# A change to a kernel

A Trainium2 kernel in raw Bass. Each change is traced through the code before it is run; then its result is given, and at the end why.

## The inputs

From the reference program:

~~~python
D_MODEL = 1024
BATCH = 1
SEQ = 256
DEPTH = 2
D_FF = 2816
A_HEADS = 8
A_KV_HEADS = 2
A_HEAD_DIM = 64
WINDOW = 128
A_BLOCK = 128
B_HEADS = 4
B_KEY_DIM = 128
B_VAL_DIM = 128
B_CHUNK = 64
C_HEADS = 16
C_Q_RANK = 256
C_KV_RANK = 256
C_NOPE = 64
C_ROPE = 32
C_V = 64
C_QBLOCK = 128
ROPE_THETA = 10000.0
LN_EPS = 1e-5
RMS_EPS = 1e-6
DEEPNORM_ALPHA = (2 * DEPTH) ** 0.25
DEEPNORM_BETA = (8 * DEPTH) ** -0.25
N_EVEN = (DEPTH + 1) // 2
N_ODD = DEPTH // 2
N_SUB = 3
A_Q_W = A_HEADS * A_HEAD_DIM
A_KV_W = A_KV_HEADS * A_HEAD_DIM
B_K_W = B_HEADS * B_KEY_DIM
B_V_W = B_HEADS * B_VAL_DIM
HYB_SPLITS = (A_Q_W, A_KV_W, A_KV_W, B_K_W, B_K_W, B_K_W, B_V_W, B_V_W)
HYB_IN = sum(HYB_SPLITS)
HYB_OUT = A_Q_W + B_V_W
MLA_DOWN = C_Q_RANK + C_KV_RANK + C_ROPE
F32 = jnp.float32
kernel_name = 'hybrid_swa_hgrn2_mla_macaron_deepnorm_adaln'
_drawn_inputs = setup_inputs
def setup_inputs(seed: int = 0) -> dict:
    key = jax.random.key(seed)
    ks = jax.random.split(key, 24)
    nrm = lambda k, shape, s: jax.random.normal(k, shape, F32) * s
    d = D_MODEL
    return {
        'x': nrm(ks[0], (BATCH, SEQ, d), 1.0),
        'c': nrm(ks[1], (BATCH, d), 1.0),
        'positions': jnp.broadcast_to(jnp.arange(SEQ, dtype=jnp.int32), (BATCH, SEQ)),
        'ada_w': nrm(ks[2], (DEPTH, d, N_SUB * 3 * d), 0.1 * d ** -0.5),
        'ada_b': nrm(ks[3], (DEPTH, N_SUB * 3 * d), 0.01),
        'ln_g': 1.0 + nrm(ks[4], (DEPTH, N_SUB, d), 0.01),
        'ln_b': nrm(ks[5], (DEPTH, N_SUB, d), 0.01),
        'ffn_w_gate': nrm(ks[6], (DEPTH, 2, d, D_FF), d ** -0.5),
        'ffn_w_up': nrm(ks[7], (DEPTH, 2, d, D_FF), d ** -0.5),
        'ffn_w_down': nrm(ks[8], (DEPTH, 2, D_FF, d), DEEPNORM_BETA * D_FF ** -0.5),
        'hyb_w_in': nrm(ks[9], (N_EVEN, d, HYB_IN), d ** -0.5),
        'hyb_w_out': nrm(ks[10], (N_EVEN, HYB_OUT, d), DEEPNORM_BETA * HYB_OUT ** -0.5),
        'attn_sink': nrm(ks[11], (N_EVEN, A_HEADS), 0.5),
        'hgrn_lb_logits': nrm(ks[12], (DEPTH + 1, B_K_W), 0.1),
        'hgrn_norm_w': 1.0 + nrm(ks[13], (N_EVEN, B_HEADS, B_VAL_DIM), 0.01),
        'mla_w_down': nrm(ks[14], (N_ODD, d, MLA_DOWN), d ** -0.5),
        'mla_q_norm': 1.0 + nrm(ks[15], (N_ODD, C_Q_RANK), 0.01),
        'mla_kv_norm': 1.0 + nrm(ks[16], (N_ODD, C_KV_RANK), 0.01),
        'mla_w_uq': nrm(ks[17], (N_ODD, C_Q_RANK, C_HEADS * (C_NOPE + C_ROPE)), C_Q_RANK ** -0.5),
        'mla_w_ukv': nrm(ks[18], (N_ODD, C_KV_RANK, C_HEADS * (C_NOPE + C_V)), C_KV_RANK ** -0.5),
        'mla_w_out': nrm(ks[19], (N_ODD, C_HEADS * C_V, d), DEEPNORM_BETA * (C_HEADS * C_V) ** -0.5),
    }
def setup_inputs(seed=0):
    import zlib
    import numpy as np
    out = dict(_drawn_inputs(seed))
    spreads = {}
    factors = {'ada_b': 6.899,
     'attn_sink': 8.0,
     'hgrn_lb_logits': 8.0,
     'hgrn_norm_w': 8.0,
     'mla_q_norm': 8.0,
     'mla_kv_norm': 8.0}
    for name, (base, spread) in spreads.items():
        noise = np.random.default_rng([zlib.crc32(name.encode()), seed]).standard_normal(out[name].shape)
        drawn = base * np.exp(spread * noise) if base else spread * noise
        out[name] = jnp.asarray(drawn.astype(out[name].dtype))
    for name, factor in factors.items():
        out[name] = (out[name] * factor).astype(out[name].dtype)
    return out
~~~

## The kernel

This version passes the check below. Parts that the changes do not touch are left out, as marked.

~~~python
import math
from contextlib import ExitStack
import numpy as np
import concourse.bass as bass
from concourse import mybir
F32 = mybir.dt.float32
F32R = mybir.dt.float32r
I32 = mybir.dt.int32
ALU = mybir.AluOpType
ACT = mybir.ActivationFunctionType
AX = mybir.AxisListType
P = 128
D = 1024
SEQ = 256
DFF = 2816
KD = D // P
NT = SEQ // P
CW = 256
# ... lines 19 to 25 left out
RING = 6
RAW = 3
SLOT = 2048
ADA_RING = 6
PIECES = KD * 3
HEAD = 2 * KD
def build(nc, A, out):
# ... lines 33 to 35 left out
    base = [0]
# ... lines 37 to 40 left out
    with ExitStack() as ctx:
        def sb(name, shape, dt=F32):
            return ctx.enter_context(nc.sbuf_tensor(name, shape, dt))
        def sem(name):
            return ctx.enter_context(nc.semaphore(name))
        w_raw = sb("w_raw", [P, RAW, SLOT])
        w_hi = sb("w_hi", [P, RING, SLOT], F32R)
        w_lo = sb("w_lo", [P, RING, SLOT], F32R)
        x = sb("x", [P, NT, D])
        hT_hi = sb("hT_hi", [P, KD, SEQ], F32R)
        hT_lo = sb("hT_lo", [P, KD, SEQ], F32R)
# ... lines 52 to 60 left out
        ident = sb("ident", [P, P])
        cols = sb("cols", [P, 260])
        mod_col = sb("mod_col", [P, 6 * PIECES])
        gate_col = sb("gate_col", [P, KD])
        mod_G = sb("mod_G", [P, 6, KD])
        mod_B = sb("mod_B", [P, 6, KD])
# ... lines 67 to 73 left out
        ada_raw = [arena[:, n:n + D] for n in (0, 1024, 2048, 4096, 5120, 6144)]
        cond = cols[:, 252:260]
        scratch = arena[:, 3072:4096]
        scratch2 = arena[:, 10240:11264]
        sg = arena[:, 7168:7680].rearrange("p (t n) -> p t n", t=NT)
        hid = arena[:, 7680:8192].rearrange("p (t n) -> p t n", t=NT)
# ... lines 80 to 122 left out
        m_o = sb("m_o", [P, NT, D])
# ... lines 124 to 137 left out
        banks = [ctx.enter_context(nc.psum_tensor(f"bank{i}", [P, 512], F32)) for i in range(8)]
        Y = [[banks[0], banks[1]], [banks[2], banks[3]]]
        G = [banks[4], banks[5]]
        T = [banks[6], banks[7]]
        raw_full = [sem(f"raw_full{i}") for i in range(RAW)]
        hi_ready = sem("hi_ready")
        lo_ready = [sem(f"lo_ready{i}") for i in range(RING)]
        slot_free = [sem(f"slot_free{i}") for i in range(RING)]
        ada_full = [sem(f"ada_full{i}") for i in range(ADA_RING)]
        piece_done = sem("piece_done")
        consts_in = sem("consts_in")
        cond_in = sem("cond_in")
# ... lines 150 to 162 stand in the diff
        x_in = [sem(f"x_in{t}") for t in range(NT)]
        ident_ready = sem("ident_ready")
        cond_ready = sem("cond_ready")
        first_mods = sem("first_mods")
        mods_ready = sem("mods_ready")
        gate_ready = sem("gate_ready")
        gu_done = sem("gu_done")
        silu_done = sem("silu_done")
        hid_ready = sem("hid_ready")
        hid_tr = sem("hid_tr")
# ... lines 173 to 180 left out
        n_tr = sem("n_tr")
        hf_act = sem("hf_act")
        hf_dve = sem("hf_dve")
        h_hi_ready = sem("h_hi_ready")
        h_ready = sem("h_ready")
# ... lines 186 to 240 left out
        cT_ready = sem("cT_ready")
        STAGE_PIECES = {0: (HEAD, 64), 2: (64, 100), 3: (100, 136), 5: (136, 144)}
# ... lines 243 to 258 stand in the diff
            c, t = UNITS[i]
            if i == 0 or i > 17:
                return []
            return [3 * (c + 1) + 2 if t else 3 * (c + 1)]
        def end_slots(i):
            c, t = UNITS[i]
            if i < 17:
                return [] if t else [3 * (c + 1) + 1] if i else [3, 4]
            return {17: [30, 31], 18: [32], 19: [33]}.get(i, [])
        def pieces_of(s):
            if s not in STAGE_PIECES:
# ... lines 270 to 276 stand in the diff
                counts = [0 if i in (10, 17) else 4 if i == 11 else 2 for i in range(1, 20)]
            n = {}
            for i, count in enumerate(counts):
# ... lines 280 to 289 left out
        FREES = {("proj", 3): 0, ("kT", 0): 2, ("proj", 6): 4, ("proj", 8): 6, ("A", 0): 8, ("A", 2): 10, ("A", 6): 12}
# ... lines 291 to 396 left out
        def out_banks(s, t):
            return ([banks[0], banks[5]], [banks[6], banks[7]])[t] if subs[s][0] == "hyb" else Y[t]
        def entry_banks(s, t):
            return Y[t] if subs[s][0] == "ffn" else (G[t], T[t])
# ... lines 401 to 407 stand in the diff
        block = ctx.enter_context(nc.Block())
        @block.sync
        def _(sp):
            def load(j):
                if j >= RAW:
                    sp.wait_ge(lo_ready[(j - RAW) % RING], (j - RAW) // RING + 1)
                n = slot_size(j) // 2
                for h in range(2):
                    load_half(j, h, n, raw_full[j % RAW])
            def load_half(j, h, n, full):
                sp.dma_start(w_raw[:, j % RAW, h * n:h * n + n], A["w"][j, :, h * n:h * n + n]).then_inc(full, 16)
            sp.dma_start(spare_row[0:1, :], A["c"]).then_inc(cond_in, 16)
            def ada_piece(a):
                s, n = divmod(a, PIECES)
                if a < HEAD:
                    if a >= 12:
                        piece_used(a - 12)
                    sp.dma_start(head_raw[a], A["ada_w"][s, n]).then_inc(head_full[a], 16)
                    return
                piece_used(a - ADA_RING if a - ADA_RING >= HEAD else 6 + a % ADA_RING)
                sp.dma_start(ada_raw[a % ADA_RING], A["ada_w"][s, n]).then_inc(ada_full[a % ADA_RING], 16)
            def piece_used(a):
                if a in COLUMN:
# ... lines 431 to 444 stand in the diff
                    ahead = 2 if s == last_sub else ADA_RING
                    def behind_lo(n):
                        if base[s] + n + RAW < ALL_SLOTS:
                            load(base[s] + n + RAW)
                    def behind_piece(a):
# ... lines 450 to 475 stand in the diff
                        for a in todo[:2]:
# ... lines 477 to 486 stand in the diff
                    behind_lo(34)
                else:
# ... lines 489 to 495 left out
            sp.wait_ge(x_ready, 2 * last_sub + 1)
            sp.dma_start(out[0, 0:P, :], x[:, 0, :]).then_inc(out_done, 16)
            for half in range(2):
                c = slice(half * 512, half * 512 + 512)
                sp.wait_ge(x_ready, 2 * last_sub + 2 + half)
                sp.dma_start(out[0, P:2 * P, c], x[:, 1, c]).then_inc(out_done, 16)
            sp.wait_ge(out_done, 48)
        @block.gpsimd
        def _(pool):
            step = Count(pool, pool_step)
            def gate_store(s):
                pool.wait_ge(gate_col_ready, s + 1)
                pool.dma_start(gate_dram[s].rearrange("(p j) -> p j", j=KD), gate_col[:, :]).then_inc(gate_out, 16)
# ... lines 509 to 613 left out
        def _(act):
            def split_hi(j0, parts=(0, 1)):
                if j0 >= ALL_SLOTS:
                    return
                n = slot_size(j0)
# ... lines 619 to 625 stand in the diff
                        act.wait_ge(proj_done, P0 + free_by_piece(old))
                    else:
                        act.wait_ge(slot_free[old % RING], sum(not free_by_piece(j) for j in range(old % RING, old + 1, RING)))
                if parts == (0,):
                    nc.scalar.activation(w_hi[:, j0 % RING, 0:n // 2], w_raw[:, j0 % RAW, 0:n // 2], ACT.Copy)
                    return
                nc.scalar.activation(w_hi[:, j0 % RING, 0:n], w_raw[:, j0 % RAW, 0:n], ACT.Copy).then_inc(hi_ready, 1)
            def enter(s, t):
                u = 2 * s + t
                act.wait_ge(n_tr, 2 * u + 1)
                if t == 0:
                    act.wait_ge(mods_ready, s)
                act.wait_ge(h_ready, 4 * u)
                own, other = entry_count(ENTRY_ACT, s, t), entry_count(ENTRY_DVE, s, t)
                for q in range(4):
                    if q in ENTRY_ACT[t]:
                        if q == 3:
                            act.wait_ge(n_tr, 2 * u + 2)
# ... lines 644 to 646 left out
                        mm.then_inc(hf_act, 1)
                        own += 1
                        act.wait_ge(hf_act, own)
                    else:
                        other += 1
                        act.wait_ge(hf_dve, other)
                    nc.scalar.activation(hT_hi[:, 2 * q:2 * q + 2, t * P:(t + 1) * P],
                                         scratch[:, q * 256:q * 256 + 256].rearrange("p (k n) -> p k n", k=2), ACT.Copy)\
                        .then_inc(h_hi_ready, 1)
            def attention_exp(m):
                act.wait_ge(s_max, m + 1)
                for a in range(2):
                    op = nc.scalar.activation(win_s[:, m % 2, a, :], win_s[:, m % 2, a, :], ACT.Exp,
                                              bias=neg_max[:, m % 2, a:a + 1], accum_out=den[:, m % 4, a:a + 1])
                op.then_inc(s_exp, 1)
            act.dma_start(x[:, 0, :], A["x"][0, 0:P, :]).then_inc(x_in[0], 16)
            act.wait_ge(cond_spread, 1)
            for half in range(2):
                op = nc.scalar.activation(c_row[:, half * 512:half * 512 + 512], G[half][:, :], ACT.Silu)
# ... lines 666 to 718 stand in the diff
                        if stage == "enter":
                            enter(s, 1)
                        elif stage in ("split", "hi"):
                            split_hi(base[s] + m[0], m[1:])
                        elif stage == "rot":
                            act.wait_ge(angle_ready, 1)
                            for v, half, sign in ((0, 0, 1.0), (0, 1, 1.0), (1, 0, -1.0), (1, 1, 1.0)):
                                op = nc.scalar.activation(rot[:, v, :, half * 16:half * 16 + 16], angle[:, v, :, :], ACT.Sin,
                                                          scale=sign)
                            op.then_inc(rot_ready, 1)
                        elif stage in ("kv_out", "cq_out"):
# ... lines 730 to 733 left out
                            nc.scalar.activation(c_nat[:, t, M_FIRST[v]:M_FIRST[v] + width], bank[:, 0:width], ACT.Copy)                                .then_inc(c_out, 1)
# ... lines 735 to 887 left out
        def _(dve):
            step = Count(dve, dve_step)
            def split_lo(j0, parts=(0, 1)):
                if j0 >= ALL_SLOTS:
                    return
                dve.wait_ge(hi_ready, j0 + 1)
                n = slot_size(j0)
                c = slice(parts[0] * n // 2, (parts[-1] + 1) * n // 2)
                op = nc.vector.tensor_tensor(w_lo[:, j0 % RING, c], w_raw[:, j0 % RAW, c], w_hi[:, j0 % RING, c].bitcast(F32),
                                             ALU.subtract)
                if parts[-1] == 1:
                    op.then_inc(lo_ready[j0 % RING], 1)
            def ada_piece(a):
                if a < HEAD:
                    dve.wait_ge(head_full[a], 16)
                else:
                    dve.wait_ge(ada_full[a % ADA_RING], 16 * ((a - HEAD) // ADA_RING + 1))
                raw = head_raw[a] if a < HEAD else ada_raw[a % ADA_RING]
                nc.vector.scalar_tensor_tensor(out=raw, in0=raw, scalar=1.0, in1=c_row[:, :], op0=ALU.mult, op1=ALU.mult,
                                               accum_out=mod_col[:, a:a + 1]).then_inc(piece_done, 1)
                s, n = divmod(a, PIECES)
                if s > 0 and n == HEAD - 1:
                    mods(s)
                if n == PIECES - 1:
                    gate_cols(s)
# ... lines 913 to 924 left out
            def entry_lo(s, t, q):
                dve.wait_ge(h_hi_ready, 4 * (2 * s + t) + q + 1)
                ks = slice(2 * q, 2 * q + 2)
# ... lines 928 to 950 left out
            def of_pieces(tile, s, first, count, each=1):
                return tile[:, s * PIECES + first:s * PIECES + first + (count - 1) * each + 1:each]
# ... lines 953 to 975 stand in the diff
                                                    in1=of_pieces(ada_bias, s, 1, KD, 2), op0=ALU.add, op1=ALU.add))
                step(nc.vector.tensor_tensor(mod_sh[:, :], of_pieces(mod_col, s, 0, KD, 2), of_pieces(ada_bias, s, 0, KD, 2),
                                             ALU.add))
# ... lines 979 to 983 left out
                nc.vector.tensor_tensor(mod_B[:, s, :], mod_B[:, s, :], mod_sh[:, :], ALU.add).then_inc(mods_ready, 1)
            def gate_cols(s):
# ... lines 986 to 992 left out
                nc.vector.tensor_scalar(gate_col[:, :], gate_col[:, :], 1.0, w, ALU.add, ALU.mult).then_inc(gate_col_ready, 1)
# ... lines 994 to 1233 left out
            def mla(s):
                for stage, m in mla_plan():
# ... lines 1236 to 1296 left out
                    elif stage == "qkT":
                        g, t = m
                        dve.wait_ge(qk4_tr, 2 * g + t + 1)
                        tok = slice(t * P, (t + 1) * P)
# ... lines 1301 to 1323 left out
            def out_lo(n, k0, bank, t):
                dve.wait_ge(o_hi, n + 1)
                hi = hT_hi[:, k0:k0 + 4, t * P:(t + 1) * P]
                nc.vector.tensor_tensor(hT_lo[:, k0:k0 + 4, t * P:(t + 1) * P],
                                        bank[:, :].rearrange("p (k n) -> p k n", k=4), hi.bitcast(F32),
                                        ALU.subtract).then_inc(o_ready, 1)
# ... lines 1330 to 1378 stand in the diff
                        for a in todo[:2]:
                            ada_piece(a)
# ... lines 1381 to 1392 stand in the diff
                        if s > 0 and i in (MIDDLE, MIDDLE + 1):
                            scale_shift(s, i - MIDDLE)
# ... lines 1395 to 1418 left out
        def _(pe):
# ... lines 1420 to 1426 left out
            def product(dst, a_hi, a_lo, b_hi, b_lo, start, stop, before=None):
                mm = nc.tensor.matmul(dst, a_hi, b_hi, start=start, stop=False)
                if before is not None:
                    mm.then_inc(before, 1)
                nc.tensor.matmul(dst, a_lo, b_hi, start=False, stop=False)
                return nc.tensor.matmul(dst, a_hi, b_lo, start=False, stop=stop)
            def slot_wait(j0):
                pe.wait_ge(lo_ready[j0 % RING], j0 // RING + 1)
            def freed(j0):
                return slot_free[j0 % RING]
# ... lines 1437 to 1583 left out
            def hybrid(s):
                for stage, m in hybrid_plan():
# ... lines 1586 to 1722 left out
                    elif stage == "out":
                        i, t, *q = m
# ... lines 1725 to 1778 stand in the diff
                            mm = product(G[i % 2][:, :], hT_hi[:, k, tok], hT_lo[:, k, tok],
                                         w_hi[:, j0 % RING, w], w_lo[:, j0 % RING, w], k == 0, k == KD - 1,
# ... lines 1781 to 1788 stand in the diff
                            mm = nc.tensor.transpose(T[i % 2][:, q * P:(q + 1) * P], hid[:, i % 2, q * P:(q + 1) * P],
# ... lines 1790 to 1797 stand in the diff
                                slot_wait(j0)
                        for half in halves:
# ... lines 1800 to 1807 left out
                        if halves[-1] == 1:
                            if c == NCH - 1:
                                mm.then_inc(y_ready, 1)
                            elif t == 1:
                                mm.then_inc(freed(j0), 1)
                    def second_half(i):
                        c, t = UNITS[i]
# ... lines 1815 to 1831 stand in the diff
                    turn(LAST)
                    down(LAST - 1, (1,))
# ... lines 1834 to 1841 left out
def _laid_out(inputs):
    n = DEPTH * N_SUB
    def pieces(a):
        a = a.reshape(n, 3, D, -1)
        both = np.stack([a[:, v].reshape(n, KD, P, -1) for v in range(2)], axis=2).reshape(n, HEAD, P, -1)
# ... lines 1847 to 1857 stand in the diff
    def hybrid():
        for c, width in ((512, 256), (2304, 512), (768, 512), (1280, 512), (1792, 512), (0, 512), (2816, 512)):
            yield from columns(np.asarray(inputs["hyb_w_in"])[0], c, width)
        yield from columns(np.asarray(inputs["hyb_w_out"])[0], 0, D)
    def latent():
        down, uq, ukv = (np.asarray(inputs[f"mla_w_{k}"])[0] for k in ("down", "uq", "ukv"))
        yield tiles(down[:, 256:512])
        queries = tiles(np.concatenate([down[:, 0:256], down[:, 512:544]], axis=1))
        yield queries[:, 0:7 * 288]
        yield queries[:, 7 * 288:]
        for g in range(4):
# ... lines 1869 to 1875 stand in the diff
    w = np.asarray(inputs["ada_w"]).reshape(DEPTH, D, N_SUB * 3, D).transpose(0, 2, 3, 1)
    bias = pieces(np.asarray(inputs["ada_b"])).reshape(n * PIECES, P)
# ... lines 1878 to 1885 stand in the diff
    import concourse.bacc as _bacc
    from concourse import mybir as _mybir
# ... lines 1888 to 1899 left out
~~~

## The check

Each version is built for the chip and then run in the instruction-level simulator with its race detector on. The run must end, and the outputs must be finite and agree with the reference within bounds. A version can fail by a data race, a semaphore race, a deadlock, NaN or inf, wrong values, a read of memory that it has not written, or a refusal by the build. The simulator fills memory that was never written with NaN and refuses most reads of bytes that still belong to an earlier tile.

## Change 1, to the kernel above

~~~diff
--- before.py
+++ after.py
@@ -150,13 +150,13 @@
         cond_spread = sem("cond_spread")
         cond_col = sem("cond_col")
         piece_col = sem("piece_col")
-        raw_first = [sem(f"raw_first{j}") for j in range(2)]
-        hi_first = sem("hi_first")
-        lo_first = [sem(f"lo_first{j}") for j in range(2)]
-        qf_act = sem("qf_act")
-        qf_dve = sem("qf_dve")
-        q_hi_ready = sem("q_hi_ready")
-        q_ready = sem("q_ready")
+        raw_first = [sem(f"raw_first{j}") for j in range(6)]
+        hi_half = sem("hi_half")
+        lo_half = sem("lo_half")
+        head_tr = sem("head_tr")
+        head_f = sem("head_f")
+        head_hi = sem("head_hi")
+        head_h = sem("head_h")
         head_full = [sem(f"head_full{a}") for a in range(HEAD)]
         gate_col_ready = sem("gate_col_ready")
         gate_out = sem("gate_out")
@@ -243,16 +243,33 @@
         GATES_IN = {0: (0, 1), 2: (2, 3), 3: (4,), 5: (5,)}
         UNITS = [(c, t) for c in range(NCH - 2) for t in range(NT)] + \
             [(c, t) for t in range(NT) for c in range(NCH - 2, NCH)]
+        FIRST_UNITS = [(c, t) for t in range(NT) for c in range(3)] + UNITS[6:]
+        BACK = 6
         LAST = len(UNITS) - 1
         MIDDLE = 9
         def pieces_done(n):
             return n - sum(a < n for a in COLUMN)
-        COLUMN = (1, 5, 9, 11, 13, 15)
+        COLUMN = (1,)
         head_raw = [arena[:, n:n + D] for n in (7168, 8192, 9216)] + [gate_row[:, :]]
-        head_raw += [w_raw[:, 2, h * D:h * D + D] for h in range(2)] + ada_raw
+        head_raw += [m_o[:, h, :] for h in range(2)] + ada_raw
         head_raw += head_raw[0:4]
-        def first_bank(t, k):
-            return Y[t][k % 2][:, k // 2 * P:k // 2 * P + P]
+        def first_block(t, k):
+            n = (2 * t + k % 2) * P
+            return T[1][:, n:n + P]
+        def units_of(s):
+            return FIRST_UNITS if s == 0 else UNITS
+        def unit_bank(s, i):
+            if s == 0 and i < BACK:
+                return (Y[0][0], Y[0][1], Y[1][0], Y[1][1], G[0], G[1])[i]
+            return G[i % 2]
+        def up_slot(s, c, k):
+            if s == 0 and c < 3:
+                return c + 3 * (k // 4)
+            return base[s] + 3 * c + k // 4
+        def down_slot(s, c):
+            if s == 0 and c < 3:
+                return 6 + c
+            return base[s] + 3 * c + 2
         def early_third(s):
             return subs[s][0] == "hyb"
         def mid_slots(i):
@@ -270,7 +287,8 @@
                 return {}
             a, end = STAGE_PIECES[s]
             if s == 0:
-                counts = [0, 1, 3, 2] + [3, 3, 3, 2] * 3 + [3, 3, 3]
+                counts = [0, 0, 0, 0, 0] + [3] * 9 + [4] + [3] * 4
+                a += 5
             elif s == 5:
                 counts = [1] * KD
             else:
@@ -401,7 +419,7 @@
         ENTRY_ACT = ((0, 2, 3), (0, 2))
         ENTRY_DVE = ((1,), (1, 3))
         def entry_count(quarters, s, t):
-            return 4 + (s - 1) * (len(quarters[0]) + len(quarters[1])) + t * len(quarters[0])
+            return (s - 1) * (len(quarters[0]) + len(quarters[1])) + t * len(quarters[0])
         def turned(k):
             n = k // 4 * 2 + k % 2
             return slice(n * P, (n + 1) * P)
@@ -431,14 +449,20 @@
                     sp.wait_ge(piece_col, COLUMN.index(a) + 1)
                 else:
                     sp.wait_ge(piece_done, pieces_done(a + 1))
+            def first_half(q, c):
+                j, h = 3 * (q // 2) + c, q % 2
+                if j >= RAW and h == 0:
+                    sp.wait_ge(lo_half, j - RAW + 1)
+                elif j >= RAW:
+                    sp.wait_ge(lo_ready[j - RAW], 1)
+                load_half(j, h, SLOT // 2, (raw_first[j], raw_full[j % RAW])[h])
             for q in range(4):
-                for n in (1, 3, 0, 2) if q >= 2 else (1, 0, 2, 3):
+                for n in (1, 0, 2) if q == 0 else (0, 1, 2):
                     ada_piece(4 * q + n)
-                if q < 2:
-                    load_half(0, q, SLOT // 2, (raw_first[0], raw_full[0])[q])
-                if q == 2:
-                    load_half(1, 0, SLOT // 2, raw_first[1])
-                    load_half(1, 1, SLOT // 2, raw_full[1])
+                first_half(q, 0)
+                ada_piece(4 * q + 3)
+                first_half(q, 1)
+                first_half(q, 2)
             for s, (kind, l, half) in enumerate(subs):
                 if kind == "ffn":
                     first, end = STAGE_PIECES[s]
@@ -450,26 +474,26 @@
                         if a + ahead < end:
                             ada_piece(a + ahead)
                     if s == 0:
-                        piece_used(4)
-                        piece_used(5)
-                        load(2)
-                        load(3)
                         ada_piece(first)
-                        load(4)
-                        for a in range(first + 1, first + 4):
-                            ada_piece(a)
-                        load(5)
-                        for a in range(first + 4, first + ADA_RING):
-                            ada_piece(a)
+                        ada_piece(first + 1)
+                        for c in range(3):
+                            load(6 + c)
+                            ada_piece(first + 2 + c)
+                        ada_piece(first + 5)
+                        behind_piece(first)
+                        for n in (6, 7, 8):
+                            behind_lo(n)
+                        for n in range(3):
+                            behind_piece(first + 1 + n)
+                            behind_lo(9 + n)
+                        behind_piece(first + 4)
                     else:
                         if s != 3:
                             sp.wait_ge(n_ready, 2 * s)
                         for a in range(first, min(first + ahead, end)):
                             ada_piece(a)
                     pieces = pieces_of(s)
-                    for i in range(20):
-                        if s == 0 and i == 1:
-                            behind_lo(4)
+                    for i in range(BACK if s == 0 else 0, 20):
                         if i == 18:
                             behind_lo(31)
                         todo = pieces.get(i, ())
@@ -477,10 +501,10 @@
                             behind_piece(a)
                         for n in mid_slots(i):
                             behind_lo(n)
-                        if i == 0 and s > 0:
+                        if i == 0:
                             behind_lo(2)
                         for n in end_slots(i):
-                            if n != 31 and (n != 4 or s > 0):
+                            if n != 31:
                                 behind_lo(n)
                         for a in todo[2:]:
                             behind_piece(a)
@@ -619,7 +643,7 @@
                 if parts == (1,):
                     nc.scalar.activation(w_hi[:, j0 % RING, n // 2:n], w_raw[:, j0 % RAW, n // 2:n], ACT.Copy).then_inc(hi_ready, 1)
                     return
-                act.wait_ge(raw_full[j0 % RAW], 32 * (j0 // RAW + 1) - (16 if j0 % RAW < 2 else 0))
+                act.wait_ge(raw_full[j0 % RAW], 32 * (j0 // RAW))
                 if j0 >= RING:
                     old = j0 - RING
                     if free_by_piece(old):
@@ -666,53 +690,72 @@
             op.then_inc(cond_ready, 1)
             act.wait_ge(consts_in, 16)
             nc.scalar.activation(cond[:, :], cond[:, :], ACT.Silu).then_inc(cond_col, 1)
-            def split_hi_half(j, h):
-                act.wait_ge((raw_first[j], raw_full[j])[h], 16)
-                c = slice(h * SLOT // 2, (h + 1) * SLOT // 2)
-                nc.scalar.activation(w_hi[:, j, c], w_raw[:, j, c], ACT.Copy).then_inc((hi_first, hi_ready)[h], 1)
+            def split_hi_half(q, c):
+                j, h = 3 * (q // 2) + c, q % 2
+                if h == 0:
+                    act.wait_ge(raw_first[j], 16)
+                else:
+                    act.wait_ge(raw_full[j % RAW], 16 * (j // RAW + 1))
+                part = slice(h * SLOT // 2, (h + 1) * SLOT // 2)
+                nc.scalar.activation(w_hi[:, j, part], w_raw[:, j % RAW, part], ACT.Copy).then_inc((hi_half, hi_ready)[h], 1)
             for q in range(4):
+                split_hi_half(q, 0)
                 act.wait_ge(first_mods, q + 1)
-                k, even = 2 * q, q % 2 == 0
-                act_done, dve_done, ready = (qf_act, qf_dve, q_hi_ready) if even else (hf_act, hf_dve, h_hi_ready)
                 for t in range(NT):
-                    area, n = (scratch, scratch2)[t], q // 2 * 2 + t
-                    act.wait_ge(n_tr, 2 * t + 1)
-                    nc.scalar.activation(area[:, k * P:(k + 1) * P], first_bank(t, k), ACT.Identity,
-                                         bias=mod_B[:, 0, k:k + 1], scale=mod_G[:, 0, k:k + 1]).then_inc(act_done, 1)
-                    act.wait_ge(act_done, n + 1)
-                    act.wait_ge(dve_done, n + 1)
-                    nc.scalar.activation(hT_hi[:, k:k + 2, t * P:(t + 1) * P],
-                                         area[:, k * P:(k + 2) * P].rearrange("p (k n) -> p k n", k=2), ACT.Copy)\
-                        .then_inc(ready, 1 if even else 2)
-                if q < 2:
-                    split_hi_half(0, q)
-                if q == 2:
-                    split_hi_half(1, 0)
-                    split_hi_half(1, 1)
+                    area, n = (scratch, scratch2)[t], 2 * q + t + 1
+                    if q < 3:
+                        act.wait_ge(head_tr, n)
+                    else:
+                        act.wait_ge(n_tr, 2 * t + 2)
+                    for k in (2 * q, 2 * q + 1):
+                        op = nc.scalar.activation(area[:, k * P:(k + 1) * P], first_block(t, k), ACT.Identity,
+                                                  bias=mod_B[:, 0, k:k + 1], scale=mod_G[:, 0, k:k + 1])
+                    op.then_inc(head_f, 1)
+                    act.wait_ge(head_f, n)
+                    op = nc.scalar.activation(hT_hi[:, 2 * q:2 * q + 2, t * P:(t + 1) * P],
+                                              area[:, 2 * q * P:(2 * q + 2) * P].rearrange("p (k n) -> p k n", k=2), ACT.Copy)
+                    if q < 3:
+                        op.then_inc(head_hi, 1)
+                    else:
+                        op.then_inc(h_hi_ready, 4)
+                split_hi_half(q, 1)
+                split_hi_half(q, 2)
             for s, (kind, _, _) in enumerate(subs):
                 if kind == "ffn":
                     def silu(i):
                         act.wait_ge(gu_done, ffn_units[s] + i + 1)
-                        nc.scalar.activation(sg[:, i % 2, :], G[i % 2][:, 0:CW], ACT.Silu).then_inc(silu_done, 1)
+                        if s == 0 and 2 <= i < BACK:
+                            act.wait_ge(hid_ready, i - 1)
+                        nc.scalar.activation(sg[:, i % 2, :], unit_bank(s, i)[:, 0:CW], ACT.Silu).then_inc(silu_done, 1)
                     def take_hi(i):
                         act.wait_ge(hid_tr, ffn_units[s] + i + 1)
                         nc.scalar.activation(fT_hi[:, i % 2, :], T[i % 2][:, 0:CW], ACT.Copy).then_inc(fT_hi_ready, 1)
-                    for i in range(LAST + 1):
+                    if s == 0:
+                        for i in range(2):
+                            silu(i)
+                            split_hi(6 + i)
+                        take_hi(0)
+                        silu(2)
+                        take_hi(1)
+                        split_hi(8)
+                        silu(3)
+                        take_hi(2)
+                        for i in (4, 5):
+                            silu(i)
+                            take_hi(i - 1)
+                            split_hi(5 + i)
+                        take_hi(5)
+                        split_hi(11)
+                    for i in range(BACK if s == 0 else 0, LAST + 1):
                         silu(i)
-                        if s == 0 and i == 0:
-                            split_hi(2)
-                        if i == 0 and s > 0:
+                        if i == 0:
                             enter(s, 1)
-                        if s == 0 and i == 1:
-                            split_hi(4)
                         for n in mid_slots(i):
                             split_hi(base[s] + n)
                         if i == 20:
                             split_hi(base[s] + 34)
                         take_hi(i)
-                        if s == 0 and i == 0:
-                            split_hi(3)
-                        for n in end_slots(i) if s > 0 or i > 0 else ():
+                        for n in end_slots(i):
                             split_hi(base[s] + n)
                 if kind == "mla":
                     for stage, m in mla_plan():
@@ -953,23 +996,24 @@
             ada_bias = cols[:, 108:252]
             def mods_of_first(q):
                 j = slice(2 * q, 2 * q + 2)
-                both = q >= 2
-                dve.wait_ge(piece_col, sum(a < 4 * q + 4 for a in COLUMN))
-                n = 2 if both else 1
-                nc.vector.scalar_tensor_tensor(out=mod_G[:, 0, 2 * q:2 * q + n], in0=T[q % 2][:, 0:n], scalar=1.0,
-                                               in1=of_pieces(ada_bias, 0, 4 * q + 1, n, 2), op0=ALU.add, op1=ALU.add)
                 dve.wait_ge(piece_done, pieces_done(4 * q + 4))
-                if not both:
-                    nc.vector.scalar_tensor_tensor(out=mod_G[:, 0, 2 * q + 1:2 * q + 2],
-                                                   in0=of_pieces(mod_col, 0, 4 * q + 3, 1), scalar=1.0,
-                                                   in1=of_pieces(ada_bias, 0, 4 * q + 3, 1), op0=ALU.add, op1=ALU.add)
+                if q == 0:
+                    dve.wait_ge(piece_col, 1)
+                    nc.vector.scalar_tensor_tensor(out=mod_G[:, 0, 0:1], in0=T[0][:, 0:1], scalar=1.0,
+                                                   in1=of_pieces(ada_bias, 0, 1, 1), op0=ALU.add, op1=ALU.add)
+                    nc.vector.scalar_tensor_tensor(out=mod_G[:, 0, 1:2], in0=of_pieces(mod_col, 0, 3, 1), scalar=1.0,
+                                                   in1=of_pieces(ada_bias, 0, 3, 1), op0=ALU.add, op1=ALU.add)
+                else:
+                    nc.vector.scalar_tensor_tensor(out=mod_G[:, 0, j], in0=of_pieces(mod_col, 0, 4 * q + 1, 2, 2), scalar=1.0,
+                                                   in1=of_pieces(ada_bias, 0, 4 * q + 1, 2, 2), op0=ALU.add, op1=ALU.add)
                 nc.vector.tensor_tensor(mod_B[:, 0, j], of_pieces(mod_col, 0, 4 * q, 2, 2),
                                         of_pieces(ada_bias, 0, 4 * q, 2, 2), ALU.add).then_inc(first_mods, 1)
-            def split_lo_half(j, h):
-                dve.wait_ge((hi_first, hi_ready)[h], j + 1)
-                c = slice(h * SLOT // 2, (h + 1) * SLOT // 2)
-                nc.vector.tensor_tensor(w_lo[:, j, c], w_raw[:, j, c], w_hi[:, j, c].bitcast(F32), ALU.subtract)\
-                    .then_inc((lo_first[j], lo_ready[j])[h], 1)
+            def split_lo_half(q, c):
+                j, h = 3 * (q // 2) + c, q % 2
+                dve.wait_ge((hi_half, hi_ready)[h], j + 1)
+                part = slice(h * SLOT // 2, (h + 1) * SLOT // 2)
+                nc.vector.tensor_tensor(w_lo[:, j, part], w_raw[:, j % RAW, part], w_hi[:, j, part].bitcast(F32), ALU.subtract)\
+                    .then_inc((lo_half, lo_ready[j])[h], 1)
             def mods(s):
                 dve.wait_ge(piece_done, pieces_done(s * PIECES + HEAD))
                 step(nc.vector.scalar_tensor_tensor(out=mod_1s[:, :], in0=of_pieces(mod_col, s, 1, KD, 2), scalar=1.0,
@@ -1330,49 +1374,65 @@
             dve.wait_ge(cond_ready, 1)
             dve.wait_ge(consts_in, 16)
             for q in range(4):
-                if q == 3:
-                    split_lo_half(1, 0)
-                    split_lo_half(1, 1)
-                for a in (4 * q, 4 * q + 2, 4 * q + 3)[:2 if q >= 2 else 3]:
+                for a in (0, 2, 3) if q == 0 else range(4 * q, 4 * q + 4):
                     ada_piece(a)
                 mods_of_first(q)
-                dve.wait_ge(first_mods, q + 1)
-                k, even = 2 * q, q % 2 == 0
-                dve_done, hi_done, ready = (qf_dve, q_hi_ready, q_ready) if even else (hf_dve, h_hi_ready, h_ready)
+                split_lo_half(q, 0)
                 for t in range(NT):
                     area = (scratch, scratch2)[t]
-                    dve.wait_ge(n_tr, 2 * t + 2)
-                    nc.vector.tensor_scalar(area[:, (k + 1) * P:(k + 2) * P], first_bank(t, k + 1), mod_G[:, 0, k + 1:k + 2],
-                                            mod_B[:, 0, k + 1:k + 2], ALU.mult, ALU.add).then_inc(dve_done, 1)
-                for t in range(NT):
-                    area = (scratch, scratch2)[t]
-                    dve.wait_ge(hi_done, (q // 2 * 2 + t + 1) * (1 if even else 2))
-                    nc.vector.tensor_tensor(hT_lo[:, k:k + 2, t * P:(t + 1) * P],
-                                            area[:, k * P:(k + 2) * P].rearrange("p (k n) -> p k n", k=2),
-                                            hT_hi[:, k:k + 2, t * P:(t + 1) * P].bitcast(F32), ALU.subtract)\
-                        .then_inc(ready, 1 if even else 2)
-                if q < 2:
-                    split_lo_half(0, q)
+                    if q < 3:
+                        dve.wait_ge(head_hi, 2 * q + t + 1)
+                    else:
+                        dve.wait_ge(h_hi_ready, 4 * t + 4)
+                    op = nc.vector.tensor_tensor(hT_lo[:, 2 * q:2 * q + 2, t * P:(t + 1) * P],
+                                                 area[:, 2 * q * P:(2 * q + 2) * P].rearrange("p (k n) -> p k n", k=2),
+                                                 hT_hi[:, 2 * q:2 * q + 2, t * P:(t + 1) * P].bitcast(F32), ALU.subtract)
+                    if q < 3:
+                        op.then_inc(head_h, 1)
+                    else:
+                        op.then_inc(h_ready, 4)
+                split_lo_half(q, 1)
+                split_lo_half(q, 2)
             for s, (kind, _, _) in enumerate(subs):
                 if kind == "ffn":
                     pieces = pieces_of(s)
                     def hidden(i):
                         dve.wait_ge(silu_done, ffn_units[s] + i + 1)
-                        nc.vector.tensor_tensor(hid[:, i % 2, :], sg[:, i % 2, :], G[i % 2][:, CW:2 * CW], ALU.mult)\
+                        if s == 0 and 2 <= i < BACK:
+                            dve.wait_ge(hid_tr, i - 1)
+                        nc.vector.tensor_tensor(hid[:, i % 2, :], sg[:, i % 2, :], unit_bank(s, i)[:, CW:2 * CW], ALU.mult)\
                             .then_inc(hid_ready, 1)
                     def take_lo(i):
                         dve.wait_ge(fT_hi_ready, ffn_units[s] + i + 1)
                         nc.vector.tensor_tensor(fT_lo[:, i % 2, :], T[i % 2][:, 0:CW], fT_hi[:, i % 2, :].bitcast(F32),
                                                 ALU.subtract).then_inc(fT_ready, 1)
-                    for i in range(20):
-                        if i != 1 or s == 0:
+                    if s == 0:
+                        first = STAGE_PIECES[0][0]
+                        hidden(0)
+                        ada_piece(first)
+                        split_lo(6)
+                        hidden(1)
+                        split_lo(7)
+                        take_lo(0)
+                        hidden(2)
+                        take_lo(1)
+                        split_lo(8)
+                        hidden(3)
+                        take_lo(2)
+                        ada_piece(first + 1)
+                        for i in (4, 5):
                             hidden(i)
-                        if i == 0 and s > 0:
+                            take_lo(i - 1)
+                            split_lo(5 + i)
+                            ada_piece(first + i - 2)
+                        take_lo(5)
+                        split_lo(11)
+                        ada_piece(first + 4)
+                    for i in range(BACK if s == 0 else 0, 20):
+                        if i != 1:
+                            hidden(i)
+                        if i == 0:
                             enter(s, 1)
-                        if s == 0 and i == 0:
-                            split_lo(2)
-                        if s == 0 and i == 1:
-                            split_lo(4)
                         if i == 18:
                             split_lo(base[s] + 31)
                         todo = pieces.get(i, ())
@@ -1381,12 +1441,12 @@
                         take_lo(i)
                         for n in mid_slots(i):
                             split_lo(base[s] + n)
-                        if i == 0 and s > 0 and not early_third(s):
+                        if i == 0 and not early_third(s):
                             split_lo(base[s] + 2)
                         for n in end_slots(i):
-                            if i == 0 and n == 4 and s > 0:
+                            if i == 0 and n == 4:
                                 hidden(1)
-                            if n != 31 and (n != 4 or s > 0):
+                            if n != 31:
                                 split_lo(base[s] + n)
                         for a in todo[2:]:
                             ada_piece(a)
@@ -1725,54 +1785,67 @@
                         if m == (0, 0):
                             pe.wait_ge(proj_read, 14)
                         out_project(s, i, t, HOUT, range(4), {0: OWIN[t] + 1, 2: t + 2}, q or (0, 1))
-            def enter_first(t):
-                pe.wait_ge(x_in[t], 16)
-                for odd in range(2):
-                    for k in range(odd, KD, 2):
-                        mm = nc.tensor.transpose(first_bank(t, k), x[:, t, k * P:(k + 1) * P], ident[:, :])
-                    mm.then_inc(n_tr, 1)
-            def columns(q):
+            def enter_first(q, t):
                 if q == 0:
-                    pe.wait_ge(cond_col, 1)
-                if q >= 2:
-                    pe.wait_ge(first_mods, q - 1)
-                for n, a in enumerate((4 * q + 1, 4 * q + 3)[:2 if q >= 2 else 1]):
-                    pe.wait_ge(head_full[a], 16)
-                    for j in range(KD):
-                        mm = nc.tensor.matmul(T[q % 2][:, n:n + 1], head_raw[a][:, j * P:(j + 1) * P], cond[:, j:j + 1],
-                                              start=j == 0, stop=j == KD - 1)
-                    mm.then_inc(piece_col, 1)
+                    pe.wait_ge(x_in[t], 16)
+                elif t == 0:
+                    pe.wait_ge(head_f, 2 * q)
+                for k in (2 * q, 2 * q + 1):
+                    mm = nc.tensor.transpose(first_block(t, k), x[:, t, k * P:(k + 1) * P], ident[:, :])
+                if q < 3:
+                    mm.then_inc(head_tr, 1)
+                else:
+                    mm.then_inc(n_tr, 2)
+            def column():
+                pe.wait_ge(cond_col, 1)
+                pe.wait_ge(head_full[1], 16)
+                for j in range(KD):
+                    mm = nc.tensor.matmul(T[0][:, 0:1], head_raw[1][:, j * P:(j + 1) * P], cond[:, j:j + 1],
+                                          start=j == 0, stop=j == KD - 1)
+                mm.then_inc(piece_col, 1)
+            def up_quarter(q, i, frees=None):
+                c, t = FIRST_UNITS[i]
+                j0 = up_slot(0, c, 2 * q)
+                if c == 0:
+                    if q < 3:
+                        pe.wait_ge(head_h, 2 * q + t + 1)
+                    else:
+                        pe.wait_ge(h_ready, 4 * t + 4)
+                if t == 0:
+                    if q % 2 == 0:
+                        pe.wait_ge(lo_half, j0 + 1)
+                    else:
+                        slot_wait(j0)
+                for k in (2 * q, 2 * q + 1):
+                    w = slice((k % 4) * 512, (k % 4 + 1) * 512)
+                    tok = slice(t * P, (t + 1) * P)
+                    mm = product(unit_bank(0, i)[:, :], hT_hi[:, k, tok], hT_lo[:, k, tok], w_hi[:, j0, w], w_lo[:, j0, w],
+                                 k == 0, k == KD - 1, frees if k == 2 * q else None)
+                if q == 1 and t == 1:
+                    mm.then_inc(freed(j0), 1)
+                if q == 3:
+                    mm.then_inc(gu_done, 1)
             pe.wait_ge(ident_ready, 3)
             pe.wait_ge(cond_in, 16)
             for half in range(2):
                 mm = nc.tensor.matmul(G[half][:, :], scratch[0:1, 0:P], spare_row[0:1, half * 512:half * 512 + 512],
                                       start=True, stop=True)
             mm.then_inc(cond_spread, 1)
-            enter_first(0)
-            columns(0)
-            enter_first(1)
-            columns(1)
+            enter_first(0, 0)
+            column()
+            enter_first(0, 1)
             for s, (kind, _, _) in enumerate(subs):
                 if kind == "ffn":
-                    def up(i, ks=range(KD)):
+                    def up(i):
                         c, t = UNITS[i]
-                        for k in ks:
+                        for k in range(KD):
                             j0 = base[s] + 3 * c + k // 4
                             if c == 0:
-                                if s == 0 and k % 4 == 0:
-                                    pe.wait_ge(q_ready, k // 4 * 2 + t + 1)
-                                if s == 0 and k % 4 == 2:
-                                    pe.wait_ge(h_ready, 2 * (k // 4 * 2 + t + 1))
-                                if s > 0 and k % 2 == 0:
+                                if k % 2 == 0:
                                     pe.wait_ge(h_ready, 4 * (2 * s + t) + k // 2 + 1)
                             elif k == 0:
                                 pe.wait_ge(hid_ready, ffn_units[s] + i - 1)
-                            if i == 0 and s == 0:
-                                if k % 4 == 0:
-                                    pe.wait_ge(lo_first[j0], 1)
-                                if k % 4 == 2:
-                                    slot_wait(j0)
-                            elif k % 4 == 0 and t == 0:
+                            if k % 4 == 0 and t == 0:
                                 slot_wait(j0)
                             w = slice((k % 4) * 512, (k % 4 + 1) * 512)
                             tok = slice(t * P, (t + 1) * P)
@@ -1781,8 +1854,7 @@
                                          owed(s) if i == 0 and k == 0 else None)
                             if k == 3 and t == 1:
                                 mm.then_inc(freed(j0), 1)
-                        if ks[-1] == KD - 1:
-                            mm.then_inc(gu_done, 1)
+                        mm.then_inc(gu_done, 1)
                     def turn(i):
                         pe.wait_ge(hid_ready, ffn_units[s] + i + 1)
                         for q in range(2):
@@ -1790,8 +1862,8 @@
                                                      ident[:, :])
                         mm.then_inc(hid_tr, 1)
                     def down(i, halves=(0, 1), frees=None):
-                        c, t = UNITS[i]
-                        j0 = base[s] + 3 * c + 2
+                        c, t = units_of(s)[i]
+                        j0 = down_slot(s, c)
                         if halves[0] == 0:
                             pe.wait_ge(fT_ready, ffn_units[s] + i + 1)
                             if t == 0:
@@ -1815,17 +1887,26 @@
                         return freed(base[s] + 3 * c + 1) if t == 1 else None
                     if s == 0:
                         for q in range(4):
-                            if q in (1, 2):
-                                columns(q + 1)
-                            for i in range(2):
-                                up(i, range(2 * q, 2 * q + 2))
+                            for i in range(3):
+                                up_quarter(q, i)
+                            if q < 3:
+                                enter_first(q + 1, 0)
+                                enter_first(q + 1, 1)
+                            up_quarter(q, 3)
+                            up_quarter(q, 4, freed(3) if q == 3 else None)
+                            if q == 3:
+                                turn(0)
+                            up_quarter(q, 5, freed(4) if q == 3 else None)
+                        for i in range(BACK - 1):
+                            turn(i + 1)
+                            down(i, frees=freed(5) if i == 0 else None)
                     else:
                         up(0)
                         enter(s, 1)
-                    for i in range(LAST):
-                        turn(i)
-                        if s > 0 or i > 0:
-                            up(i + 1)
+                    for i in range(BACK - 1 if s == 0 else 0, LAST):
+                        if s > 0 or i >= BACK:
+                            turn(i)
+                        up(i + 1)
                         if i < LAST - 1:
                             down(i, frees=second_half(i + 1))
                     down(LAST - 1, (0,), second_half(LAST))
@@ -1847,11 +1928,16 @@
         return np.concatenate([both, a[:, 2].reshape(n, P, KD, -1).transpose(0, 2, 1, 3)], axis=1)
     def tiles(a):
         return a.reshape(-1, P, a.shape[1]).transpose(1, 0, 2).reshape(P, -1)
-    def ffn(l, half):
+    def ffn(l, half, ahead=0):
         gate, up, down = (np.asarray(inputs[f"ffn_w_{k}"])[l, half] for k in ("gate", "up", "down"))
+        chunks = []
         for c in range(0, DFF, CW):
             both = np.concatenate([gate[:, c:c + CW], up[:, c:c + CW]], axis=1)
-            yield from (tiles(both[:D // 2]), tiles(both[D // 2:]), tiles(down[c:c + CW]))
+            chunks.append((tiles(both[:D // 2]), tiles(both[D // 2:]), tiles(down[c:c + CW])))
+        for v in range(3):
+            yield from (chunk[v] for chunk in chunks[:ahead])
+        for chunk in chunks[ahead:]:
+            yield from chunk
     def columns(a, c, width):
         rows = SLOT // width * P
         return (tiles(a[r:r + rows, c:c + width]) for r in range(0, a.shape[0], rows))
@@ -1869,7 +1955,7 @@
             yield tiles(uq[:, g * 384:g * 384 + 384])
             yield tiles(ukv[:, g * 512:g * 512 + 512])
         yield from columns(np.asarray(inputs["mla_w_out"])[0], 0, D)
-    slots = [*ffn(0, 0), *hybrid(), *ffn(0, 1), *ffn(1, 0), *latent(), *ffn(1, 1)]
+    slots = [*ffn(0, 0, 3), *hybrid(), *ffn(0, 1), *ffn(1, 0), *latent(), *ffn(1, 1)]
     packed = np.zeros((len(slots), P, SLOT), np.float32)
     for j, slot in enumerate(slots):
         packed[j, :, :slot.shape[1]] = slot
@@ -1878,8 +1964,7 @@
     rows = [np.asarray(inputs[k]).reshape(-1, P) for k in ("ln_g", "ln_b", "hgrn_lb_logits")]
     rows += [bias, np.asarray(inputs["c"]).reshape(KD, P)]
     ada = pieces(w)
-    for a in (1, 5, 9, 11, 13, 15):
-        ada[0, a] = ada[0, a].reshape(P, KD, P).transpose(2, 1, 0).reshape(P, D)
+    ada[0, 1] = ada[0, 1].reshape(P, KD, P).transpose(2, 1, 0).reshape(P, D)
     return {**inputs, "ada_w": ada, "w": packed, "cols": np.concatenate(rows).T}
 def kernel(**inputs):
     import numpy as _np
~~~

### Trace

1. Hunks in order.
- Semaphores: `raw_first` grows to 6; `hi_half`, `lo_half`, `head_tr`, `head_f`, `head_hi`, `head_h` replace the `q*`/`*_first` ones.
- `FIRST_UNITS`, `BACK = 6`, `COLUMN = (1,)`; `head_raw[4:6]` move to `m_o`; `first_block` in `T[1]`; `unit_bank`, `up_slot`, `down_slot`.
- `pieces_of(0)`: new counts, `a += 5`.
- `entry_count` loses its 4.
- SP: `first_half`, new load order.
- ACT: `split_hi` wait `32 * (j0 // RAW)`; new head; `silu` on `unit_bank`.
- DVE: `mods_of_first`, `split_lo_half`, new head and prologue.
- PE: `enter_first(q, t)`, `column`, `up_quarter`, `down_slot`, prologue.
- Host: first nine slots reordered; only piece 1 transposed.

2. Slot order. `ffn(0,0,3)` yields first halves as slots 0-2, second halves 3-5, down 6-8. `up_slot(0,c,2q) = c + 3*(q//2)` and `down_slot = 6+c` agree. In a slot k%4 = 0,1 lie in half 0, so even q needs `lo_half`, odd q `slot_wait`. Chunk 3 resumes at slot 9.

3. `raw_full`. Slots 0-5 add 16 each (h=1), so each raw index holds 32 after the head. Slot 6 adds 32: 64 = `32*(6//3)`; slot 9: 96. The head waits 16 then 32. Load of slot 3 half 0 waits `lo_half >= 1` (slot 0 half 0 subtracted), half 1 waits `lo_ready[0] >= 1`, which follows ACT's wait for 16, so no two loads fill one threshold. `hi_ready` and `hi_half` count in order j = 0..5.

4. `slot_free`. Slots 0-2 free at q=1, t=1, on an `mm` with no other increment. Slots 3, 4 free through `before` in `up_quarter(3,4)` and `(3,5)`, issued after the last readers (units 3, 4); slot 5 through `down(0, frees=freed(5))`. The lines of `down` that use `frees` are left out. Slots 6-8 free at `down(3..5)` (t=1), 10 through `second_half(7)`. Matmuls complete in program order per the Trainium skill, TensorE page, so these increments cover earlier reads.

5. Pieces. Prologue does 16-20 (five); counts sum to 27+4+12 = 43 from 21, ending at 64. The `enumerate(counts)` body is left out; the other branch runs over i = 1..19 with 19 entries, so the five zeros cover i = 1..5 and unit 6 gets three. SP issues 16-21, then `behind_piece(16..20)` issues 22-26, then 21 onward. `piece_used(12-12..15-12)`: piece 1 via `piece_col`, others via `pieces_done`; DVE order 0,2,3,4,... gives a-th count a for a≥2.

6. `m_o` as piece buffer: shape `[P, NT, D]`, so `m_o[:, h, :]` is `[P, D]`; the DMA writes it before `ada_piece` reads it under `head_full`. Its later users are left out.

7. `entry_count`. The head no longer increments `hf_act` or `hf_dve`, so the first entry (s=1) starts at 0. `n_tr` ends at 4, `h_hi_ready` and `h_ready` at 8, as before. Waits `n_tr >= 2t+2` and `4t+4` hit whole increments.

8. `T[1]` bank. Tile 0 uses columns 0-255, tile 1 256-511, both in bank 7. Can ACT read tile 0 while PE writes tile 1? For q=0: PE runs `enter_first(0,0)` (inc `head_tr` to 1), `column()`, `enter_first(0,1)`. ACT waits `first_mods >= 1`, then `head_tr >= 1`, and reads `first_block(0,k)`. `first_mods` follows `piece_col`, which follows `column`, issued before `enter_first(0,1)`. Nothing makes ACT's tile-0 read wait for the tile-1 transposes, and `enter_first(0,1)` waits only `x_in[1]`. For q≥1: `enter_first(q,0)` waits `head_f >= 2q`; `enter_first(q,1)` has no wait (`elif t == 0`) and follows at once. ACT at t=0 waits `head_tr >= 2q+1`, a value that the tile-0 transposes reach; `first_mods >= q+1` comes from DVE, whose chain reaches no PE work later than that behind `head_hi` of q-1. So ACT reads bank 7 columns 0-255 unordered against PE writes of columns 256-511, all 128 partitions. The Trainium skill, PSUM page, states that two engines on the same bank and quadrant collide even on disjoint columns, and asks for guards by bank. In the old code each tile had its own banks `Y[t]`, and ACT and DVE read different ones. At q=3 the same holds with `n_tr >= 2` against the writes that raise it to 4. The pair is unordered on every schedule.

9. `T[0]`: `column` writes column 0, DVE reads after `piece_col`; next write `turn(0)` follows `hid_ready >= 1`, later on DVE. `T[1]` at `turn(1)`: `hid_ready >= 2` follows `silu(1)`, after ACT's head reads with `head_f` awaited. Both closed.

10. `G` banks. Units 4, 5 write `G[0]`, `G[1]` at q=0 after `head_h`, which follows DVE's `cond_ready` wait, so the Silu read of the spread is done. `up(6)` waits `hid_ready >= 5`, hidden(4), the last reader of `G[0]`; `up(7)` waits 6.

11. `Y` banks. `down(0)` (c=0, t=0) writes `Y[0]`, held by units 0, 1; `turn(1)` before it waits `hid_ready >= 2`. `down(3)` writes `Y[1]`, held by units 2, 3; `turn(4)` waits 5. Ordered.

12. `sg`/`hid`: `silu(i)` waits `hid_ready >= i-1`, `hidden(i)` waits `hid_tr >= i-1`. `sg` (7168-7680) and `hid` alias `head_raw[12]`; `silu(0)` follows `first_mods >= 4`, after piece 12 is read. `turn(2)` overwrites `T[0]` after `down(0)`'s `fT_ready >= 1`; `take_hi(2)` rewrites `fT_hi[0]` after `hid_tr >= 3`, from `turn(2)`, issued after `down(0)`.

13. `scratch[0:1, 0:P]` feeds the spread matmul; ACT writes it after `cond_spread`. `area` columns per q are disjoint; the same-engine read follows `head_f >= n`.

14. Deadlock test. SP q=2 half load waits `lo_half >= 1`, done in DVE q=0. `split_hi(9)` needs `slot_free[3]` (PE q=3) and load 9, behind `lo_ready[0] >= 2` and `behind_piece(16)`, both early in DVE. `down(0)` needs slot 6 lo, before `take_lo(0)`. `split_lo(11)` needs `freed(5)` at `down(0)`. Load 12 waits `split_lo(9)`, piece 23 waits piece 17, both before unit 6. No cycle appears.

15. Weighing. Counts, values and aliasing close. The one open fault is step 8: ACT's read of `first_block(0,k)` against PE's transposes into `first_block(1,k)` in bank 7, met first at q=0 and repeated at each q. The bytes are disjoint, so it shows only as a bank conflict, which the check lists under data races. The forecast is a data race on `T[1]`.

Verdict before the run: it fails with a data race (chance of passing: 25 in 100).

### Result

The version failed with a data race.

~~~text
PsumBankConflict: PSUM bank conflict (core 0): Activation READ(bank7) and the earlier PE WRITE(bank7) both use PSUM bank 7, partitions 0-31, and nothing orders them: the earlier instruction is PE instruction #14 and engine Activation is only synchronized with PE instructions through #12.
Prior Instruction I-4619 :  PE Matmult out=[dt.float32@bank7_set+384:[[512, 128], [1, 128]]] in=[dt.float32@ident_set:[[128, 128], [1, 128]], dt.float32@x_set+1152:[[2048, 128], [1, 128]]] start_tensor_calc=True stop_tensor_calc=True is_transpose=True tile_size=(128, 128) tile_position=(0, 0)  update:S[head_tr]++1
Current Instruction I-1016 : ACT Activation wait:S[head_tr]>=1 out=[dt.float32@arena_set+3072:[[11264, 128], [1, 128]]] in=[dt.float32@bank7_set:[[512, 128], [1, 128]], dt.float32@mod_B_set:[[48, 128], [1, 1]], dt.float32@mod_G_set:[[48, 128], [1, 1]], 0] func=ActivationFunctionType.Identity 
~~~

## Trying a fix

Step 8 found this fault. Activation waits `head_tr` >= 1 and reads tile 0 from bank7, with Activation synchronized with PE through #12. PE #14 transposes tile 1 into bank7 at offset 384 and only raises `head_tr` afterwards. Each tile needs its own bank, clear of `column`'s output in `T[0]`.

~~~diff
--- before.py
+++ after.py
@@ -255,6 +255,6 @@
         head_raw += head_raw[0:4]
         def first_block(t, k):
-            n = (2 * t + k % 2) * P
-            return T[1][:, n:n + P]
+            n = (1 + k % 2) * P
+            return T[t][:, n:n + P]
         def units_of(s):
             return FIRST_UNITS if s == 0 else UNITS
~~~

Tile 0 moves to `T[0]` columns 128-383 and tile 1 to the same columns of `T[1]`, so tile 1's transposes leave tile 0's bank alone. `column` keeps column 0, and its writes precede `piece_col`, which the reads follow. The next quarter waits for `head_f` of both tiles. The new risk is `T[0]` shared with `column` and DVE's read, which `first_mods` closes. Left-out users of `m_o` could still hide a fault. Chance of passing: 82 in 100.

The patched version passed the check.

The run confirms that one bank per tile cures the fault; the patched version was not run on a chip. It adds no wait and gives up no overlap between tile 1's transposes and ACT's tile-0 reads, only the packing of both tiles into `T[1]`. A wait in `enter_first(q, 1)` for ACT's tile-0 read, `head_f >= 2 * q + 1`, is another place to mend, untested here.

## Why change 1 failed

The rule comes from the Trainium skill, "PSUM — Partial Sum Buffer": two engines on one bank and quadrant at once collide even on disjoint columns, so the guard goes by bank. By that page a chip raises `PSUM_COLLISION` and the reader mostly gets wrong data when the accesses overlap in time. Before the change, `first_bank` gave each tile its own banks `Y[t]`.

The trace in hindsight. Step 8 decided it, and it holds: it named the pair in bank 7 and its repeats at q≥1 and q=3, all of which the patch covers. Step 9 describes the failing version; in the patched version `enter_first(q, 0)` also writes `T[0]`, ordered by `head_f` from q=1 on. Steps 4, 5 and 6 rested on left-out lines: the use of `frees` in `down`, the `enumerate(counts)` body, and the later users of `m_o`. The patched version leaves all of these as they were and passes, which settles those three doubts and the deadlock test of step 14 for the simulator. The trace named no second fault, and the run showed none.

To carry over. When a change packs blocks that had separate PSUM banks into one bank, check that any two accesses to that bank and quadrant by different engines are ordered, in either direction, even where their columns differ.
